# A change to a kernel

A Trainium2 kernel in Tile. Each change is traced through the code before it is run; then its result is given, and at the end why.

## The inputs

From the reference program:

~~~python
D_MODEL = 1024
BATCH = 1
SEQ = 128
DEPTH = 2
DEC_BATCH = 1
DEC_SEQ = 1024
PAST_LEN = 256
GRID_W = 64
EPS = 1e-6
NEG_INF = -1e30
BRANCH_W = D_MODEL // 2
N_BRANCH = 3
CONV_K = 3
NA_HEADS = 8
NA_HD = BRANCH_W // NA_HEADS
WIN_R = 8
WIN_C = 16
QCB = 16
KC = 2 * WIN_C
NCB = GRID_W // QCB
ATT_BLOCK = 128
GLA_HEADS = 4
GLA_DV = BRANCH_W // GLA_HEADS
GLA_DK = GLA_DV // 2
GLA_KW = GLA_HEADS * GLA_DK
GLA_RANK = 16
GLA_TAU = 16.0
GLA_CHUNK = 64
ROPE_BASE = 10000.0
SPLIT_SIZES = (BRANCH_W, BRANCH_W, BRANCH_W, BRANCH_W,
               BRANCH_W, BRANCH_W, BRANCH_W, BRANCH_W,
               GLA_KW, GLA_KW, BRANCH_W, BRANCH_W, GLA_RANK, GLA_RANK)
D_IN = sum(SPLIT_SIZES)
SPLIT_IDX = tuple(int(i) for i in np.cumsum(SPLIT_SIZES)[:-1])
kernel_name = 'hybrid_conv_natten_gla_diffusion_step'
_first_inputs = setup_inputs
_narrow_inputs = setup_inputs
~~~

The reference program's inputs, by name, type and shape:

~~~text
x_prompt: float32 [1, 128, 1024]
x_sample: float32 [1, 1024, 1024]
c: float32 [1, 1024]
cache_k: float32 [1, 2, 8, 256, 64]
cache_v: float32 [1, 2, 8, 256, 64]
state_fwd: float32 [1, 2, 4, 64, 128]
state_bwd: float32 [1, 2, 4, 64, 128]
c_ctx: float32 [1024]
norm_w: float32 [2, 1024]
w_ada: float32 [2, 1024, 3072]
b_ada: float32 [2, 3072]
w_in: float32 [2, 1024, 5664]
conv_w: float32 [2, 3, 512]
q_norm_w: float32 [2, 64]
k_norm_w: float32 [2, 64]
rpb: float32 [2, 8, 15, 31]
w_alpha: float32 [2, 2, 16, 256]
b_alpha: float32 [2, 2, 256]
gla_norm_w: float32 [2, 128]
w_branch: float32 [2, 3, 512, 1024]
w_gate: float32 [2, 1024, 3072]
b_gate: float32 [2, 3072]
w_out: float32 [2, 1024, 1024]
~~~

## The kernel

This version passes the check below. Parts that the changes do not touch are left out, as marked.

~~~python
from contextlib import ExitStack
import concourse.bass as bass
import concourse.tile as tile
from concourse import bass_isa, mybir
from concourse._compat import with_exitstack
F32 = mybir.dt.float32
F32R = mybir.dt.float32r
I32 = mybir.dt.int32
ACTF = mybir.ActivationFunctionType
ALU = mybir.AluOpType
AX = mybir.AxisListType
PSUM = bass.MemoryType.PSUM
DRAM = bass.MemoryType.DRAM
DEPTH = 2
D = 1024
KD = 8
TP = 128
TL = 1024
T = TP + TL
NT = T // 128
NCH = 3
CH = 384
CTX = 256
NH = 8
HD = 64
BW = 512
GH = 4
DK = 64
DV = 128
EPS = 1e-6
BIG = 1e30
DMAX = 30.0
XA, BA, CA, GA, QN, KN, VN, GN, QG, KG, VG, GG, LR = (
# ... lines 34 to 40 stand in the diff
class Pace:
    def __init__(self):
        self.clock = 0.0
        self.main = 0.0
        self.later = []
        self.side = None
        self.rate = 1.0
        self.credit = 0.0
        self.busy = False
        self.draining = False
        self.n = 0
    def add(self, us):
# ... lines 53 to 57 left out
        if self.side is not None:
            self.credit += us * self.rate
            while self.side is not None and self.credit >= 1.0:
                self.credit -= 1.0
                self.step()
    def run(self, until):
        self.busy = True
        while self.later and self.later[0][0] <= until:
            self.later.pop(0)[2]()
        self.busy = False
    def defer(self, us, fn):
        self.n += 1
        self.later.append((self.clock + us, self.n, fn))
        self.later.sort(key=lambda x: x[:2])
# ... lines 72 to 80 left out
    def start(self, side, rate):
        self.side, self.rate, self.credit = side, rate, 0.0
    def drain(self):
        self.draining = True
        while self.side is not None:
            self.step()
        self.draining = False
    def wait(self, us):
        until = self.clock + us
        while self.clock < until and not self.draining:
            yield
@with_exitstack
def hybrid_step(ctx: ExitStack, tc: tile.TileContext, io: dict):
    nc = tc.nc
    act, dve, gps, pe, sp = nc.scalar, nc.vector, nc.gpsimd, nc.tensor, nc.sync
    pace = Pace()
    def pool(name, bufs=2, side="left", **kw):
        return tc.tile_pool(name=name, bufs=bufs, side=side, reuse_waits="tile", **kw)
# ... lines 99 to 103 left out
    mm = ctx.enter_context(tc.tile_pool(name="mm", bufs=2, space=PSUM))
    big = ctx.enter_context(tc.tile_pool(name="big", bufs=2, space=PSUM))
    sm = ctx.enter_context(tc.tile_pool(name="sm", bufs=2, space=PSUM))
    def mul_(out, lhsT, rhs, us, **kw):
        pe.matmul(out, lhsT, rhs, **kw)
        pace.add(us)
    def tr_(out, in_):
        pe.transpose(out, in_, ident)
        pace.add(0.11)
    def load_const(name, shape):
        t = const.tile(shape, F32, name=name)
        sp.dma_start(t, io[name])
# ... lines 116 to 119 left out
    gps.memset(mhalf, -0.5)
    def rsqrt(v, n, scale, tag):
        a = st.tile([128, n], F32, name="rs_a", tag=f"rsa{tag}")
        dve.tensor_scalar(a, v, scale, EPS, op0=ALU.mult, op1=ALU.add)
        y = st.tile([128, n], F32, name="rs_y", tag=f"rsy{tag}")
        gps.tensor_tensor(y, a, mhalf[:, 0:n], op=ALU.pow)
# ... lines 126 to 128 left out
        dve.tensor_scalar(u, u, -0.5, 1.5, op0=ALU.mult, op1=ALU.add)
# ... lines 130 to 134 left out
    def raw_w(pieces, nk):
        cols = sum(p.shape[2] for p in pieces)
        raw = wraw()
        view = raw[:, 0:nk * cols].rearrange("p (k c) -> p k c", k=nk)
        o = 0
        for p in pieces:
            sp.dma_start(view[:, :, o:o + p.shape[2]], p)
            o += p.shape[2]
        return raw, nk, nk * cols
    def split_w(raw, nk, n, lo_engine):
        view = lambda t: t[:, 0:n].rearrange("p (k c) -> p k c", k=nk)
        hi = wp.tile([128, HW_], F32R, name="whi", tag="whi")
        lo = wp.tile([128, HW_], F32R, name="wlo", tag="wlo")
        act.copy(hi[:, 0:n], raw[:, 0:n])
        lo_engine.tensor_tensor(lo[:, 0:n], raw[:, 0:n], hi[:, 0:n].bitcast(F32), op=ALU.subtract)
        return view(hi), view(lo)
    def load_w(pieces, nk, lo_engine=gps):
# ... lines 152 to 154 left out
    H = {}
    built = set()
    def ensure(t):
        while t not in built:
            pace.run(pace.later[0][0])
    def half(pieces, kh):
        return [p[:, 4 * kh:4 * kh + 4, :] for p in pieces]
    def mode_b(pieces, src, evac, ready=None):
        if ready is None:
            raws = [raw_w(half(pieces, kh), 4) for kh in range(2)]
            ready = split_w(*raws[0], gps), raws[1]
        halves = ready[0], split_w(*ready[1], dve)
        cols = halves[0][0].shape[2]
        for t in range(NT):
            if src is H:
                ensure(t)
            c, o = divmod(t * 128, CH)
            ps = mm.tile([128, 512], F32, name="ps", tag="mm")
            n = 0
            for k in range(KD):
                wh, wl = halves[k // 4]
                hh, hl = src[c][0][:, k, o:o + 128], src[c][1][:, k, o:o + 128]
                for a, b in ((hh, wh), (hh, wl), (hl, wh)):
                    mul_(ps[:, 0:cols], a, b[:, k % 4, :], cols / 2350.0, start=n == 0, stop=n == 3 * KD - 1)
                    n += 1
            evac(t, ps)
    def mode_a(wts, src, nk, c):
        wh, wl = wts
        ps = mm.tile([128, 512], F32, name="ps", tag="mm")
        n = 0
        for k in range(nk):
            hh, hl = src[c][0][:, k, :], src[c][1][:, k, :]
# ... lines 187 to 202 left out
        ps = sm.tile([128, 512], F32, name="psm", tag="sm")
# ... lines 204 to 219 left out
    def ada_columns(l, part, ks, rows):
        ps = sm.tile([128, 512], F32, name="psm", tag="sm")
        n = ks.stop - ks.start
        pv = ps[:, 0:2 * n].rearrange("p (k s) -> p k s", s=2)
        for k in range(n):
            mul_(pv[:, k, :], rows[:, k * 128:(k + 1) * 128], C["sel"], 0.06, start=True, stop=True)
        for s in range(2):
            to = (mod_a if part else mod_b)[l][:, s, ks]
# ... lines 228 to 242 left out
                    ps = sm.tile([128, 512], F32, name="psm", tag="sm")
# ... lines 244 to 249 left out
    def new_chunk(c):
        hh = hp.tile([128, KD, CH], F32R, name="hhi", tag="hhi")
        hl = hp.tile([128, KD, CH], F32R, name="hlo", tag="hlo")
        H[c] = (hh, hl)
# ... lines 254 to 260 left out
    def h_build(l, t, xh, hpool):
# ... lines 262 to 264 left out
        ps = big.tile([128, 1024], F32, name="psb", tag="big")
        pv = ps.rearrange("p (k t) -> p k t", k=KD)
        for k in range(KD):
            tr_(pv[:, k, :], xh[:, k * 128:(k + 1) * 128])
        for kh in range(2):
            ks = slice(4 * kh, 4 * kh + 4)
            h_piece(l, t, pv[:, ks, :], ks, hpool)
    def h_piece(l, t, pv, ks, hpool):
# ... lines 273 to 276 left out
        hh, hl = H[c]
        hs = hpool.tile([128, n, 128], F32, name="hs", tag="hs", bufs=3)
        for i in range(n):
            k = ks.start + i
            if n > 2 and i == n - 1:
                dve.tensor_scalar(hs[:, i], pv[:, i], a[:, s, k:k + 1], b[:, s, k:k + 1], op0=ALU.mult, op1=ALU.add)
            else:
                act.activation(hs[:, i], pv[:, i], ACTF.Identity, scale=a[:, s, k:k + 1], bias=b[:, s, k:k + 1])
        dve.tensor_copy(hh[:, ks, o:o + 128], hs)
        (gps if n > 2 and ks.start else dve).tensor_tensor(hl[:, ks, o:o + 128], hs, hh[:, ks, o:o + 128].bitcast(F32),
                                                           op=ALU.subtract)
    def build_later(l, t, xh, hpool, stack, us):
# ... lines 289 to 292 left out
        pace.defer(us, go)
    def first_unit(ip, ia, store, pieces):
        xs, rows, box = [], {}, {}
        adaw = lambda: ia.tile([128, 1024], F32, name="adaw", tag="adaw", bufs=6)
        unit = [wview(io["w_in"], 0, VG, 256)]
# ... lines 298 to 313 left out
        def build(nb, *ts):
            ps = sm.tile([128, 512], F32, name="psm", tag="sm")
            pv = ps.rearrange("p (i k t) -> p i k t", i=2, k=2)
            for i, t in enumerate(ts):
                for k in range(2):
                    o = (2 * nb + k) * 128
                    tr_(pv[:, i, k, :], xs[t][:, o:o + 128])
            for i, t in enumerate(ts):
                h_piece(0, t, pv[:, i], slice(2 * nb, 2 * nb + 2), ip)
        def product(ps, t, k0, k1):
            c, o = divmod(t * 128, CH)
            for k in range(k0, k1):
                wh, wl = halves[k // 4]
                hh, hl = H[c][0][:, k, o:o + 128], H[c][1][:, k, o:o + 128]
                for n, (a, b) in enumerate(((hh, wh), (hh, wl), (hl, wh))):
                    mul_(ps, a, b[:, k % 4, :], 0.109, start=k == 0 and n == 0, stop=k == KD - 1 and n == 2)
        def add(nb, t):
# ... lines 331 to 333 left out
        sp.dma_start(ident, io["ident"])
        C.update({n: load_const(n, sh) for n, sh in (
            ("sel", [128, 2]), ("norm_w", [128, DEPTH, KD]), ("b_ada_c", [128, DEPTH, 2, KD]))})
        for t in range(NT):
            x = ip.tile([128, D], F32, name="xin", tag="xin", bufs=NT)
            sp.dma_start(x, xsrc(0, t))
            xs.append(x)
# ... lines 341 to 356 left out
        halves.append(split_w(*raws[1], gps))
        acc = []
        for _ in range(2):
            ps = big.tile([128, 1024], F32, name="psb", tag="big")
            acc += [ps[:, 0:256], ps[:, 512:768]]
        for _ in range(2):
            acc.append(mm.tile([128, 512], F32, name="ps", tag="mm")[:, 0:256])
        for nb in range(1, 4):
            modulation(nb)
            add(nb - 1, 0)
            add(nb - 1, 1)
            columns(nb)
            for i in range(4):
                build(nb, 2 * i, 2 * i + 1)
                add(nb - 1, 2 + i)
# ... lines 372 to 374 left out
        ready = split_w(*raws[0], gps), raws[1]
        for t in range(NT):
            built.add(t)
            if t < len(acc):
                add(3, t)
                store(t, acc[t])
            else:
                ps = mm.tile([128, 512], F32, name="ps", tag="mm")
                product(ps[:, 0:256], t, 0, KD)
                store(t, ps)
        return ready
    def late_consts():
        c = {n: load_const(n, sh) for n, sh in (
            ("selb", [128, 2, 128]), ("tri", [128, 2, 130]), ("gmask", [128, 2, 128]), ("ropec", [128, 8, 64]), ("ropes", [128, 8, 64]),
            ("amask", [128, 1]), ("bmul", [48, 32]), ("badd", [48, 32]), ("q_norm_w", [128, DEPTH]), ("k_norm_w", [128, DEPTH]),
            ("gla_norm_w", [128, DEPTH]), ("conv_w", [128, DEPTH, 4, 3]), ("b_gate", [128, DEPTH, 24]))}
        dve.tensor_scalar(c["q_norm_w"], c["q_norm_w"], -(HD ** -0.5), None, op0=ALU.mult)
        for n in ("gla_norm_w", "conv_w", "b_gate"):
            dve.tensor_scalar(c[n], c[n], 0.5, None, op0=ALU.mult)
        return c
    def dtile(name, shape, l):
        return dr.tile(shape, F32, name=name, tag=f"{name}{l}")
    class Scratch:
        def __init__(self, l):
# ... lines 399 to 406 stand in the diff
            self.oid = dtile("oid", [T, BW], l)
            self.ord = dtile("ord", [T, BW], l)
            self.qtd = dtile("qtd", [8, 128, BW], l)
            self.ond = dtile("ond", [BW, T], l)
            self.ogd = dtile("ogd", [BW, T], l)
            self.yd = [dtile(f"y{b}d", [BW, T], l) for b in range(3)]
            self.t2d = dtile("t2d", [48, NH * 15 * 32], l)
    def layer(l):
        d = Scratch(l)
        win = lambda c0, n: wview(io["w_in"], l, c0, n)
        fw_stack = ExitStack()
        fw = fw_stack.enter_context(pool(f"fw_{l}"))
        s1_stack = ExitStack()
        with ExitStack() as s0_stack:
            projections(l, d, win, s1_stack, s0_stack, fw)
        main_us = 52.0 + 188.0 + 47.0 + (19.0 if l + 1 < DEPTH else 8.0)
        extras = []
        def extra():
            while extras:
                try:
                    next(extras[0])
                    return
                except StopIteration:
                    extras.pop(0)
# ... lines 431 to 437 stand in the diff
            s1_stack.close()
            pace.start(side(), RATE_G)
        pace.defer(14.0, begin)
        with pool(f"vp_{l}") as vp:
            values(l, d, win, vp)
        cv_stack = ExitStack()
        cvp = cv_stack.enter_context(pool(f"cv_{l}"))
        extras = [adaln(l, 2, cvp, wraw)]
        if l + 1 < DEPTH:
            extras += [adaln(l + 1, 0, cvp, wraw), adaln(l + 1, 1, cvp, wraw)]
        for m in range(4):
            conv(l, m, win, fw, cvp, d.yd[0], extra)
        for m in range(4):
            gated(l, m, win, fw, "y1", "th", GG, d.ogd, keep(d.yd[2]), extra)
        while extras:
            extra()
        pace.drain()
        cv_stack.close()
        fw_stack.close()
        merge_out(l, d, win)
    def rope_store(l, d, fw, off):
        def evac(t, ps):
            out = fw.tile([128, 256], F32, name="ro", tag="y1")
            dst = d.qkd[t * 128:(t + 1) * 128, off:off + 256]
            if t == 0:
                act.copy(out, ps[:, 0:256])
                sp.dma_start(dst, out)
                return
            t1 = fw.tile([128, 256], F32, name="rp1", tag="th")
            dve.tensor_tensor(t1.rearrange("p (h e) -> p h e", h=GH), ps[:, 0:256].rearrange("p (h e) -> p h e", h=GH),
                              C["ropec"][:, t - 1, :].unsqueeze(1).to_broadcast([128, GH, DK]), op=ALU.mult)
            ov = out.rearrange("p (h g s i) -> p h g s i", h=GH, s=2, i=16)
            xv = ps[:, 0:256].rearrange("p (h g s i) -> p h g s i", h=GH, s=2, i=16)
            sv = C["ropes"][:, t - 1, :].rearrange("p (g s i) -> p g s i", s=2, i=16)
            for s in range(2):
                dve.tensor_tensor(ov[:, :, :, s, :], xv[:, :, :, 1 - s, :],
                                  sv[:, :, s, :].unsqueeze(1).to_broadcast([128, GH, 2, 16]), op=ALU.mult)
            gps.tensor_tensor(out, out, t1, op=ALU.add)
            sp.dma_start(dst, out)
# ... lines 477 to 488 stand in the diff
            if tt == 0:
# ... lines 490 to 498 stand in the diff
    def alpha_weights(l, s0):
        raw = s0.tile([98, BW], F32, name="walr", bufs=1)
        hi = s0.tile([98, BW], F32R, name="walh", bufs=1)
        out = s0.tile([98, BW], F32R, name="wal3", bufs=1)
        sp.dma_start(raw, io["w_alpha"][l])
        act.copy(hi, raw)
        dve.scalar_tensor_tensor(out, hi.bitcast(F32), C["amask"][0:98, :], raw, op0=ALU.mult, op1=ALU.subtract)
        return out
    def projections(l, d, win, s_stack, s0_stack, fw):
        vp = s0_stack.enter_context(pool(f"vg_{l}"))
        store = store_unit(l, d.vgd, 0, vp)
        unit = [win(VG + 256, 256), win(LR, 32)]
        ready = None
        if l == 0:
            E = mybir.EngineType
            with tc.manual_schedule(engines={E.Activation, E.DVE, E.Pool, E.SP}), ExitStack() as ph:
                ready = first_unit(ph.enter_context(pool("ip", 2, "right")), ph.enter_context(pool("ia", 2, "right")),
                                   store, unit)
            tc.no_sync_barrier()
        else:
            mode_b([win(VG, 256)], H, store)
# ... lines 520 to 522 left out
        gps.memset(lr3[:, :, 96:98].bitcast(F32), -1.0)
        wal3 = alpha_weights(l, s0)
        inner = store_unit(l, d.vgd, 256, vp)
        def evac_vl(t, ps):
            inner(t, ps)
            dve.tensor_copy(lr[:, t, :], ps[:, 256:288])
            if t % 3 == 2:
                r = slice(t - 2, t + 1)
                act.mul(lr3[:, r, 0:32], lr[:, r, :], -1.0)
                act.mul(lr3[:, r, 32:64], lr[:, r, :], -1.0)
                dve.scalar_tensor_tensor(lr3[:, r, 64:96], lr[:, r, :], -1.0, lr3[:, r, 0:32].bitcast(F32),
                                         op0=ALU.mult, op1=ALU.subtract)
        mode_b(unit, H, evac_vl, ready)
        decay = {}
        def lr_t(t):
            ps = sm.tile([128, 512], F32, name="psm", tag="sm")
            tr_(ps[0:98, 0:128], lr3[:, t, :].bitcast(F32))
# ... lines 540 to 542 left out
        def lr_z(t):
            c, tt = divmod(t, 3)
            if tt == 0:
                decay["ez"] = s0.tile([128, 3, BW], F32, name="ez", tag="ez", bufs=1)
                decay["zm"] = s0.tile([128, 3, BW], F32, name="zm", tag="zm", bufs=1)
            ez, zm = decay["ez"], decay["zm"]
            ps = sm.tile([128, 512], F32, name="psm", tag="sm")
            mul_(ps, decay[t], wal3, 0.218, start=True, stop=True)
            act.activation(ez[:, tt, :], ps, ACTF.Abs)
            dve.tensor_scalar(zm[:, tt, :], ps, 0.0, None, op0=ALU.min)
            if tt == 2:
                act.activation(ez, ez, ACTF.Exp, scale=-1.0)
                act.activation(ez, ez, ACTF.Ln, bias=1.0)
                gps.tensor_tensor(zm, zm, ez, op=ALU.subtract)
                sp.dma_start(d.lad[c * CH:(c + 1) * CH, :].rearrange("(t p) c -> p t c", p=128), zm)
        for t in range(NT):
            pace.defer(1.0 + 6.0 * t, lambda t=t: lr_t(t))
            pace.defer(4.0 + 6.0 * t, lambda t=t: lr_z(t))
        for s, c0 in enumerate((QG, KG)):
            mode_b([win(c0, 256)], H, rope_store(l, d, fw, 256 * s))
# ... lines 563 to 565 left out
        kwb = s1.tile([128, HD], F32, name="kwb", bufs=1)
        sp.dma_start(kwb, io["k_norm_row"][l:l + 1, :].to_broadcast([128, HD]))
        def qk_unit(c0, u, w, cache):
            box = {}
            def pair(ku, c, pr):
                ps2 = sm.tile([128, 512], F32, name="psm", tag="sm")
                for t3 in range(3):
                    tr_(ps2[:, t3 * 128:(t3 + 1) * 128], ku[:, t3, pr * 128:(pr + 1) * 128])
                hi = s1.tile([128, CH], F32R, name="qhi", tag="qhi", bufs=3)
                lo = s1.tile([128, CH], F32R, name="qlo", tag="qlo", bufs=3)
                f0 = (4 * u + 2 * pr) * HD
                if cache is not None:
                    act.activation(hi, ps2[:, 0:CH], ACTF.Identity, scale=w[:, l:l + 1])
                    dve.scalar_tensor_tensor(lo, ps2[:, 0:CH], w[:, l:l + 1], hi.bitcast(F32),
                                             op0=ALU.mult, op1=ALU.subtract)
                    for s, x in ((0, hi), (1, lo)):
                        sp.dma_start(d.kd[s, f0:f0 + 128, c * CH:(c + 1) * CH], x.bitcast(F32))
                    return
                qf = s1.tile([128, CH], F32, name="qf", tag="qf", bufs=1)
                o = 0 if c else TP
                r = CH * c // 64 - 2 if c else 0
                n = (CH - o) // 64
                if c == 0:
                    act.activation(qf[:, 0:TP], ps2[:, 0:TP], ACTF.Identity, scale=w[:, l:l + 1])
# ... lines 590 to 593 left out
                dve.tensor_tensor(lo, qf, hi.bitcast(F32), op=ALU.subtract)
                for s, x in ((0, hi), (1, lo)):
                    if c == 0:
                        sp.dma_start(d.qpd[s, f0:f0 + 128, :], x[:, 0:TP].bitcast(F32))
                    sp.dma_start(d.qld[f0:f0 + 128, 4 * s:4 * s + 4, 16 * r:16 * (r + n)],
                                 x[:, o:].rearrange("p (j x) -> p j x", j=4).bitcast(F32))
            def evac(t, ps):
                c, tt = divmod(t, 3)
                if tt == 0:
                    box[0] = s1.tile([128, 3, 256], F32, name="ku", tag="ku", bufs=4)
                ku = box[0]
                act.copy(ku[:, tt, :], ps[:, 0:256])
                if tt < 2:
                    return
                sq = s1.tile([128, 3, 256], F32, name="sq", tag="sq")
                act.activation(sq, ku, ACTF.Square)
                red = st.tile([128, 12], F32, name="red")
                dve.tensor_reduce(red, sq.rearrange("p t (h d) -> p (t h) d", d=HD), axis=AX.X, op=ALU.add)
                r = rsqrt(red, 12, 1.0 / HD, "q")
                kv = ku.rearrange("p t (h d) -> p (t h) d", d=HD)
                dve.tensor_tensor(kv, kv, r.unsqueeze(2).to_broadcast([128, 12, HD]), op=ALU.mult)
                if cache is not None and c == 0:
                    kc = s1.tile([128, 4, HD], F32, name="kc", bufs=1)
                    dve.tensor_tensor(kc, ku[:, 0, :].rearrange("p (h d) -> p h d", d=HD),
                                      kwb.unsqueeze(1).to_broadcast([128, 4, HD]), op=ALU.mult)
                    sp.dma_start(cache[0, l, 4 * u:4 * u + 4].rearrange("h t d -> t h d"), kc)
                for pr in range(2):
                    pace.defer(10.0 + 1.5 * pr, lambda pr=pr: pair(ku, c, pr))
            mode_b([win(c0 + u * 256, 256)], H, evac)
        def ctx_keys(tt):
            ck = s1.tile([128, NH, HD], F32, name="ck", tag="ck", bufs=1)
            sp.dma_start(ck, io["cache_k"][0, l, :, tt * 128:(tt + 1) * 128, :].rearrange("h t d -> t h d"))
            def go():
                ps2 = sm.tile([128, 512], F32, name="psm", tag="sm")
                for pr in range(4):
                    tr_(ps2[:, pr * 128:(pr + 1) * 128], ck.rearrange("p h d -> p (h d)")[:, pr * 128:(pr + 1) * 128])
                hi = s1.tile([128, 4, 128], F32R, name="ckhi", tag="ckhi", bufs=1)
                lo = s1.tile([128, 4, 128], F32R, name="cklo", tag="cklo", bufs=1)
                pv = ps2.rearrange("p (r t) -> p r t", r=4)
                act.copy(hi, pv)
                dve.tensor_tensor(lo, pv, hi.bitcast(F32), op=ALU.subtract)
                for s, src in ((0, hi), (1, lo)):
                    sp.dma_start(d.kd[s, :, T + tt * 128:T + (tt + 1) * 128].rearrange("(r p) t -> p r t", p=128),
                                 src.bitcast(F32))
            pace.defer(10.0, go)
        for u in range(2):
            ctx_keys(u)
            qk_unit(KN, u, C["k_norm_w"], io["new_k"])
        for u in range(2):
            qk_unit(QN, u, C["q_norm_w"], None)
    def score_bias(l, d, s1):
        rp = io["rpb"][l:l + 1, :]
        for h in range(0, NH, 2):
            tw = s1.tile([48, 30, 32], F32, name="tw", bufs=1)
            tb = s1.tile([48, 30, 32], F32, name="tb", bufs=1)
            for j in range(3):
                src = bass.AP(tensor=rp.tensor, offset=rp.offset + 8 * j + h * 960, ap=[[1, 16], [64, 30], [1, 32]])
                sp.dma_start(tw[16 * j:16 * j + 16], src)
            dve.tensor_tensor(tb, tw[:, :, ::-1], C["bmul"].unsqueeze(1).to_broadcast([48, 30, 32]), op=ALU.mult)
            gps.tensor_tensor(tb, tb, C["badd"].unsqueeze(1).to_broadcast([48, 30, 32]), op=ALU.add)
            sp.dma_start(d.t2d[:, h * 480:(h + 2) * 480], tb.rearrange("p a b -> p (a b)"))
# ... lines 655 to 726 stand in the diff
            if bias is None:
                dve.tensor_reduce(mn, ps[:, 0:n], axis=AX.X, op=ALU.min)
                act.activation(p[:, 0:n], ps[:, 0:n], ACTF.Exp, bias=mn, scale=-1.0, accum_out=sums)
# ... lines 730 to 791 stand in the diff
        ph = ExitStack()
        g0 = ph.enter_context(pool(f"g0_{l}", 1, "right"))
        su = g0.tile([128, 8, BW], F32, name="su")
        al = g0.tile([128, NT, GH, 2], F32, name="al")
        fl = g0.tile([128, NT, GH, 2], F32, name="fl")
        dec = g0.tile([128, NT, GH], F32, name="dec")
        p1 = ExitStack()
        g1 = p1.enter_context(pool(f"g1_{l}", 2, "right"))
        state = {}
        loaded = {}
        def load(c):
# ... lines 803 to 805 left out
            qk1 = g1.tile([128, BW], F32, name="qk1", tag="qk1")
            la = g1.tile([128, GH, 2, DK], F32, name="la", tag="la")
            vg = g1.tile([128, BW], F32, name="vg", tag="vg", bufs=4)
# ... lines 809 to 812 left out
        def stage_a(c):
            qk1, la, vg = loaded.pop(c)
            qk = g1.tile([128, 2 * GH, 2, DK], F32, name="qk", tag="qk", bufs=1)
            gps.tensor_copy(qk, qk1.rearrange("p (h d) -> p h d", d=DK).unsqueeze(2).to_broadcast([128, 2 * GH, 2, DK]))
            dp = big.tile([128, 1024], F32, name="psb", tag="big")
            d4 = dp.rearrange("p (b x) -> p b x", b=2)[:, :, 0:264].rearrange("p b (h x) -> p b h x", x=132)
            for h in range(GH):
                for s in range(2):
                    mul_(d4[64 * s:64 * s + 64, h // 2, h % 2, 0:130], la[:, h, s, :], C["tri"][:, s, :], 0.141,
                         start=True, stop=True, tile_position=(0, 64 * s))
# ... lines 823 to 827 left out
            gps.tensor_copy(al[:, c], e1[:, :, 128:130])
            gps.tensor_tensor(dec[:, c], al[:, c, :, 0], al[:, c, :, 1], op=ALU.mult)
            yield
            tp_ = big.tile([128, 1024], F32, name="psb", tag="big")
            tv = tp_.rearrange("p (s h t) -> p s h t", s=2, h=GH)
            for s in range(2):
                for h in range(GH):
                    tr_(tv[:, s, h, :], qk[:, s * GH + h].rearrange("p s d -> p (s d)"))
            qt = g1.tile([128, GH, 128], F32, name="gqt", tag="gqt")
            kt = g1.tile([128, GH, 128], F32, name="gkt", tag="gkt")
            dve.scalar_tensor_tensor(qt, tv[:, 0], DK ** -0.5, e1[:, :, 0:128], op0=ALU.mult, op1=ALU.mult)
            dve.tensor_tensor(kt, tv[:, 1], e2, op=ALU.mult)
            if c:
                sp.dma_start(d.qtd[c - 1], qt.rearrange("p h t -> p (h t)"))
            state[c] = (qt, kt, vg)
            yield
        def stage_b(c):
            qt, kt, vg = state[c]
            ap_ = big.tile([128, 1024], F32, name="psb", tag="big")
            av = ap_.rearrange("p (s h t) -> p s h t", s=2, h=GH)
            for s in range(2):
                r0 = 64 * s
                for h in range(GH):
                    mul_(av[:, s, h, :], kt[r0:r0 + 64, h, :], qt[r0:r0 + 64, h, :], 0.218, start=True, stop=True)
# ... lines 852 to 854 left out
            gps.tensor_tensor(am[:, 0], am[:, 0], am[:, 1], op=ALU.add)
            yield
            kp = sm.tile([128, 512], F32, name="psm", tag="sm")
            for h in range(GH):
                tr_(kp[:, h * 128:(h + 1) * 128], kt[:, h, :])
            ktok = g1.tile([128, BW], F32, name="ktok", tag="ktok")
            act.copy(ktok, kp)
            state[c] = (am, ktok, vg)
            yield
        def stage_c(c):
            am, ktok, vg = state.pop(c)
            up = sm.tile([128, 512], F32, name="psm", tag="sm")
            for h in range(GH):
                mul_(up[:, h * 128:(h + 1) * 128], ktok[:, h * 128:(h + 1) * 128], vg[:, h * 128:(h + 1) * 128], 0.218,
                     start=True, stop=True)
            if c == 0:
                sn = g1.tile([128, GH, DV], F32, name="sn", tag="gqt")
                dve.tensor_tensor(sn, up.rearrange("p (h v) -> p h v", h=GH),
                                  al[:, 0, :, 1:2].to_broadcast([128, GH, DV]), op=ALU.mult)
                sp.dma_start(io["new_sf"][0, l].rearrange("h k v -> k h v"), sn[0:64])
                sp.dma_start(io["new_sb"][0, l].rearrange("h k v -> k h v"), sn[64:128])
            else:
                dve.tensor_tensor(su[:, c - 1, :].rearrange("p (h v) -> p h v", h=GH), up.rearrange("p (h v) -> p h v", h=GH),
                                  al[:, c, :, 1:2].to_broadcast([128, GH, DV]), op=ALU.mult)
            yield
            opp = sm.tile([128, 512], F32, name="psm", tag="sm")
            for h in range(GH):
                mul_(opp[:, h * 128:(h + 1) * 128], am[:, 0, h, :], vg[:, h * 128:(h + 1) * 128], 0.218, start=True, stop=True)
            oi = g1.tile([128, BW], F32, name="oi", tag="oi", bufs=1)
            act.copy(oi, opp)
            sp.dma_start(d.oid[c * 128:(c + 1) * 128, :], oi)
            yield
        load(0)
        load(1)
        yield from pace.wait(6.0)
        for c in range(NT + 2):
            if c < NT:
                yield from stage_a(c)
                load(c + 2)
            if 1 <= c <= NT:
                yield from stage_b(c - 1)
            if c >= 2:
                yield from stage_c(c - 2)
# ... lines 898 to 900 left out
        gps.partition_all_reduce(fa, fm, 128, bass_isa.ReduceOp.max)
# ... lines 902 to 904 left out
        sp.dma_start(S[0:64], io["state_fwd"][0, l].rearrange("h k v -> k h v"))
        sp.dma_start(S[64:128], io["state_bwd"][0, l].rearrange("h k v -> k h v"))
        for i in range(8):
            nS = g1.tile([128, GH, DV], F32, name="gs", tag=("qk1", "la")[i % 2])
            for s, c in ((0, i), (1, 7 - i)):
                r = slice(64 * s, 64 * s + 64)
                u = su[r, c, :].rearrange("p (h v) -> p h v", h=GH)
                if i < 7:
                    for h in range(GH):
                        dve.scalar_tensor_tensor(nS[r, h], S[r, h], dec[r, c + 1, h:h + 1], u[:, h], op0=ALU.mult, op1=ALU.add)
                if s:
                    gps.tensor_tensor(u, S[r], al[r, c + 1, :, 0:1].to_broadcast([64, GH, DV]), op=ALU.mult)
                else:
                    for h in range(GH):
                        act.mul(u[:, h], S[r, h], al[r, c + 1, h, 0:1])
# ... lines 920 to 930 left out
        O = []
# ... lines 932 to 935 left out
        yield from pace.wait(20.0)
        for c in range(1, NT):
            load_q(c + 2)
            qt, o = qts[c], O[c // 3][:, c % 3, :]
            opp = sm.tile([128, 512], F32, name="psm", tag="sm")
# ... lines 941 to 957 left out
        yield from pace.wait(16.0)
        for c, o3 in enumerate(O):
            for h in range(GH):
                ps2 = sm.tile([128, 512], F32, name="psm", tag="sm")
# ... lines 962 to 1002 left out
                    ps = sm.tile([128, 512], F32, name="psm", tag="sm")
# ... lines 1004 to 1053 left out
        act.activation(th, ps, ACTF.Tanh, scale=0.5)
        dve.scalar_tensor_tensor(th, th, 1.0, ps, op0=ALU.add, op1=ALU.mult)
        gps.tensor_tensor(th, th, y1, op=ALU.mult)
# ... lines 1057 to 1069 left out
    def merge_out(l, d, win):
# ... lines 1071 to 1073 left out
        M = {}
        def split_m(c, ks):
            hh, hl = M[c]
            act.copy(hh[:, ks], mv[c][:, ks])
            dve.tensor_tensor(hl[:, ks], mv[c][:, ks], hh[:, ks].bitcast(F32), op=ALU.subtract)
        with ExitStack() as p1:
            yp = p1.enter_context(pool(f"yp_{l}", 3))
            for b in (0, 2, 1):
# ... lines 1082 to 1084 left out
                    Y[c] = [yp.tile([128, 4, CH], F32R, name=f"y{x}", tag=f"y{x}", bufs=3) for x in "hl"]
# ... lines 1086 to 1098 left out
                for m in range(KD):
# ... lines 1100 to 1102 left out
                    for c in range(NCH):
# ... lines 1104 to 1107 left out
                        if last and m == KD - 1:
                            hh = hp.tile([128, KD, CH], F32R, name="hhi", tag="hhi")
                            hl = hp.tile([128, KD, CH], F32R, name="hlo", tag="hlo")
# ... lines 1111 to 1139 left out
        for u in range(4):
            def evac(t, ps):
                cs = slice(u * 256, (u + 1) * 256)
                tmp = op.tile([128, 256], F32, name="otmp", tag="otmp", bufs=4)
                act.copy(tmp, ps[:, 0:256])
                dve.tensor_tensor(tmp, tmp, gb[:, 0 if t == 0 else 1, cs], op=ALU.mult)
                gps.tensor_tensor(X[t][:, cs], X[t][:, cs], tmp, op=ALU.add)
                if u < 3:
                    return
                if l + 1 < DEPTH:
                    sp.dma_start(xd[t], X[t])
                    xh = h_stats(X[t], op)
                    build_later(l + 1, t, xh, hw, ph, 10.0)
                else:
                    sp.dma_start(xout(t), X[t])
# ... lines 1155 to 1171 left out
def _constants():
# ... lines 1173 to 1195 left out
    rs = np.stack([-sin, sin], 2).reshape(TL, 64)
# ... lines 1197 to 1234 left out
def kernel(**inputs):
# ... lines 1236 to 1239 left out
    io = {k: nc.dram_tensor(f"in_{k}", v.shape, mybir.dt.from_np(v.dtype), kind="ExternalInput").ap()
          for k, v in arrays.items()}
    for k, shape in _OUTS:
        io[k] = nc.dram_tensor(f"out_{k}", shape, F32, kind="ExternalOutput").ap()
# ... lines 1244 to 1247 left out
~~~

## The check

Each version is built for the chip and then run in the instruction-level simulator with its race detector on. The run must end, and the outputs must be finite and agree with the reference within bounds. A version can fail by a data race, a semaphore race, a deadlock, NaN or inf, wrong values, a read of memory that it has not written, or a refusal by the build. The simulator fills memory that was never written with NaN and refuses most reads of bytes that still belong to an earlier tile. Tile gives a tile its slot at its first write; tiles of one tag take their slots in the order in which the code first writes them, while other ready work may be reordered; a deadlock over slots is found when the kernel is built.

## Change 1, to the kernel above

~~~diff
--- before.py
+++ after.py
@@ -34,7 +34,7 @@
     0, 512, 1024, 1536, 2048, 2560, 3072, 3584, 4096, 4352, 4608, 5120, 5632)
 KCS = (0, 8, 24, 32)
 JT = (0, 1, 1, 2)
-BIAS_W = 1920
+BIAS_W = 1664
 BIAS_AT = ((0, 0), (384, 1), (1024, 1))
 HW_ = 1152
 RATE_G = 0.8
@@ -399,8 +399,8 @@
             self.qpd = dtile("qpd", [2, BW, TP], l)
             self.qld = dtile("qld", [BW, 8, 256], l)
             self.kd = dtile("kd", [2, BW, T + CTX], l)
-            self.vd = dtile("vd", [T, BW], l)
-            self.vw = dtile("vw", [4, 16, 32 * BW], l)
+            self.vd = dtile("vd", [T, 2 * BW], l)
+            self.vw = dtile("vw", [4, 16, 64 * BW], l)
             self.qkd = dtile("qkd", [T, BW], l)
             self.vgd = dtile("vgd", [T, BW], l)
             self.lad = dtile("lad", [T, BW], l)
@@ -431,7 +431,7 @@
         def side():
             yield from gla(l, d)
             left = main0 + main_us - pace.main
-            pace.rate = 3 * NH * 9 / max(left - 20.0, 40.0)
+            pace.rate = NH * 23 / max(left - 20.0, 40.0)
             yield from attention(l, d)
         main0 = pace.main
         def begin():
@@ -477,12 +477,26 @@
         return evac
     def values(l, d, win, vp):
         for u in range(2):
-            mode_b([win(VN + u * 256, 256)], H, store_unit(l, d.vd, u * 256, vp, io["new_v"], u))
+            mode_b([win(VN + u * 256, 256)], H, split_values(l, d, vp, u))
         for j in range(4):
             a = d.vd[TP + KCS[j]:TP + KCS[j] + 1, :]
-            src = bass.AP(tensor=a.tensor, offset=a.offset, ap=[[64 * BW, 16], [1, 32 * BW]])
+            src = bass.AP(tensor=a.tensor, offset=a.offset, ap=[[128 * BW, 16], [1, 64 * BW]])
             sp.dma_start(d.vw[j], src)
-    def store_unit(l, dst, off, vp, cache=None, u=0):
+    def split_values(l, d, vp, u):
+        def evac(t, ps):
+            vs = vp.tile([128, 4, 2, HD], F32R, name="vs", tag="vs", bufs=3)
+            pv = ps[:, 0:256].rearrange("p (h d) -> p h d", d=HD)
+            act.copy(vs[:, :, 0, :], pv)
+            dve.tensor_tensor(vs[:, :, 1, :], pv, vs[:, :, 0, :].bitcast(F32), op=ALU.subtract)
+            if t == 0:
+                vc = vp.tile([128, 256], F32, name="vc", bufs=1)
+                act.copy(vc, ps[:, 0:256])
+                sp.dma_start(io["new_v"][0, l, 4 * u:4 * u + 4].rearrange("h t d -> t h d"),
+                             vc.rearrange("p (h d) -> p h d", d=HD))
+            sp.dma_start(d.vd[t * 128:(t + 1) * 128, u * 512:(u + 1) * 512],
+                         vs.rearrange("p h s d -> p (h s d)").bitcast(F32))
+        return evac
+    def store_unit(l, dst, off, vp):
         box = {}
         def evac(t, ps):
             c, tt = divmod(t, 3)
@@ -490,9 +504,6 @@
                 box[0] = vp.tile([128, 3, 256], F32, name="vs", tag="vs")
             vs = box[0]
             act.copy(vs[:, tt, :], ps[:, 0:256])
-            if cache is not None and t == 0:
-                sp.dma_start(cache[0, l, 4 * u:4 * u + 4].rearrange("h t d -> t h d"),
-                             vs[:, 0, :].rearrange("p (h d) -> p h d", d=HD))
             if tt == 2:
                 sp.dma_start(dst[c * CH:(c + 1) * CH, off:off + 256].rearrange("(t p) c -> p t c", p=128), vs)
         return evac
@@ -655,72 +666,77 @@
     def attention(l, d):
         ph = ExitStack()
         a1 = ph.enter_context(pool(f"a1_{l}", 2, "right"))
-        head, group = {}, {}
+        keys, cvals, pairs, state = {}, {}, {}, {}
         bts = [a1.tile([128, BIAS_W], F32, name="bt", tag=f"bt{g}", bufs=1) for g in range(2)]
         for bt in bts:
             gps.memset(bt, BIG)
             for b0 in (384, 1024):
                 gps.memset(bt[:, b0:b0 + 256], 0.0)
-        def load_bias(h, g):
+        def load_bias(h, k):
             tw = NH * 480
-            for r in range(8):
-                rs = min(max(8 * g + r - 4, 0), 8)
-                w0, d0 = (rs - 4 * g) * 32, rs - (8 * g + r) + 7
-                a = d.t2d[0:1, h * 480 + d0 * 32:h * 480 + d0 * 32 + 1]
-                sp.dma_start(bts[g][16 * r:16 * r + 16].rearrange("p (j x) -> p j x", j=3)[:, :, w0:w0 + 256],
-                             bass.AP(tensor=a.tensor, offset=a.offset, ap=[[tw, 16], [16 * tw, 3], [1, 256]]))
+            for g, runs in ((0, ((0, 5), (5, 1), (6, 1), (7, 1))), (1, ((0, 1), (1, 1), (2, 1), (3, 1), (4, 4)))):
+                for r, n in runs:
+                    rs = min(max(8 * g + r - 4, 0), 8)
+                    w0, d0 = (rs - 4 * g) * 32 + 640 * k, rs - (8 * g + r) + 7
+                    o = 16 * k * tw + h * 480 + d0 * 32
+                    a = d.t2d[0:1, 0:1]
+                    sp.dma_start(bts[g][16 * r:16 * (r + n), w0:w0 + 256],
+                                 bass.AP(tensor=a.tensor, offset=a.offset + o, ap=[[-32, n], [tw, 16], [1, 256]]))
         def load_keys(h):
             kt = a1.tile([128, T + CTX], F32, name="kt", tag="kt")
             for p in range(2):
                 sp.dma_start(kt[64 * p:64 * p + 64, :], d.kd[p, h * HD:h * HD + HD, :])
-            return kt.bitcast(F32R)
-        def load_values(h):
-            f0 = h * HD
-            vt = a1.tile([128, 19, HD], F32, name="vt", tag="vt")
-            sp.dma_start(vt[:, 0:16, :], bass.AP(tensor=d.vw.tensor, offset=d.vw.offset + f0,
-                                                 ap=[[BW, 128], [128 * BW, 16], [1, HD]]))
-            sp.dma_start(vt[:, 16:18, :], io["cache_v"][0, l, h].rearrange("(t p) d -> p t d", p=128))
-            sp.dma_start(vt[:, 18, :], d.vd[0:TP, f0:f0 + HD])
-            return vt
-        def load_group(h, g):
-            f0 = h * HD
-            load_bias(h, g)
-            qt = a1.tile([128, 2, 4, 128], F32, name="qt", tag="qt")
+            keys[h] = kt.bitcast(F32R)
+        def load_context(h):
+            qp = a1.tile([128, 2, TP], F32, name="qp", tag="qp", bufs=1)
             for p in range(2):
-                sp.dma_start(qt[64 * p:64 * p + 64].rearrange("p s j x -> p (s j) x"),
-                             d.qld[f0:f0 + HD, :, 128 * g:128 * g + 128])
-            ot = a1.tile([64, 8, 64], F32, name="ot", tag="ot", bufs=1)
-            return bts[g], qt.bitcast(F32R), ot
+                sp.dma_start(qp[64 * p:64 * p + 64], d.qpd[:, h * HD:h * HD + HD, :].rearrange("s f t -> f s t"))
+            raw = a1.tile([128, 2, HD], F32, name="vraw", tag="vraw", bufs=1)
+            sp.dma_start(raw, io["cache_v"][0, l, h].rearrange("(t p) d -> p t d", p=128))
+            vc = a1.tile([128, 2, 2, HD], F32R, name="vc", tag="vc")
+            act.copy(vc[:, :, 0, :], raw)
+            gps.tensor_tensor(vc[:, :, 1, :], raw, vc[:, :, 0, :].bitcast(F32), op=ALU.subtract)
+            vn = a1.tile([128, 128], F32, name="vn", tag="vn")
+            sp.dma_start(vn, d.vd[0:TP, h * 128:(h + 1) * 128])
+            cvals[h] = qp.bitcast(F32R), vc.rearrange("p t s d -> p t (s d)"), vn.bitcast(F32R)
+        def load_pair(h, j):
+            qt = a1.tile([128, 2, 256], F32, name="qt", tag="qt")
+            for p in range(2):
+                sp.dma_start(qt[64 * p:64 * p + 64],
+                             d.qld[h * HD:h * HD + HD].rearrange("f (s j) x -> f s j x", s=2)[:, :, j, :])
+            vt = a1.tile([128, 4, 128], F32, name="vt", tag="vt", bufs=3)
+            sp.dma_start(vt, bass.AP(tensor=d.vw.tensor, offset=d.vw[j:j + 1, 0:1, 0:1].offset + h * 128,
+                                     ap=[[2 * BW, 128], [256 * BW, 4], [1, 128]]))
+            pairs[h, j] = qt.bitcast(F32R), vt.bitcast(F32R)
+        def ahead(n):
+            if n >= len(items):
+                return
+            h, g, j = items[n]
+            if g < 0:
+                load_keys(h)
+                load_context(h)
+            elif g == 0:
+                load_pair(h, j)
         def stage_a(i):
             h, g, j = items[i]
-            s = {}
+            kr = keys[h]
+            ps = big.tile([128, 1024], F32, name="psb", tag="big")
             if g < 0:
-                if h:
-                    head[h] = load_keys(h), load_values(h)
-                kr, _ = head[h]
-                qp = a1.tile([128, 2, TP], F32, name="qp", tag="qp", bufs=1)
-                for p in range(2):
-                    sp.dma_start(qp[64 * p:64 * p + 64], d.qpd[:, h * HD:h * HD + HD, :].rearrange("s f t -> f s t"))
-                qr = qp.bitcast(F32R)
-                ps = big.tile([128, 1024], F32, name="psb", tag="big")
+                qr = cvals[h][0]
                 for x in range(2):
                     mul_(ps[:, 0:TP], qr[:, x, :], kr[:, 0:TP], 0.107, start=x == 0, stop=x == 1)
                 lo, n, bias = 0, TP, None
             else:
-                kr, _ = head[h]
-                if j == 0 and i > 1:
-                    group[h, g] = load_group(h, g)
-                bt, qr, _ = group[h, g]
+                qr = pairs[h, j][0][:, :, 128 * g:128 * g + 128]
                 klat = kr[:, TP:T].rearrange("p (r c) -> p r c", c=64)
                 b0, form = BIAS_AT[JT[j]]
                 wo, co, lo = (128, 512, 128) if form == 0 else (512, 256, 256)
-                ps = big.tile([128, 1024], F32, name="psb", tag="big")
                 for x in range(2):
-                    mul_(ps[:, wo:wo + 384], qr[:, x, j, :], klat[:, 4 * g:4 * g + 12, KCS[j]:KCS[j] + 32], 0.163,
+                    mul_(ps[:, wo:wo + 384], qr[:, x, :], klat[:, 4 * g:4 * g + 12, KCS[j]:KCS[j] + 32], 0.163,
                          start=x == 0, stop=x == 1)
                 for x in range(2):
-                    mul_(ps[:, co:co + 256], qr[:, x, j, :], kr[:, T:T + CTX], 0.109, start=x == 0, stop=x == 1)
-                n, bias = 640, bt[:, b0:b0 + 640]
+                    mul_(ps[:, co:co + 256], qr[:, x, :], kr[:, T:T + CTX], 0.109, start=x == 0, stop=x == 1)
+                n, bias = 640, bts[g][:, b0:b0 + 640]
             p = a1.tile([128, 640], F32, name="prob", tag="prob")
             mn = st.tile([128, 1], F32, name="mn", bufs=3)
             sums = st.tile([128, 1], F32, name="sums", bufs=3)
@@ -730,62 +746,90 @@
             else:
                 dve.tensor_tensor_reduce(p[:, 0:n], ps[:, lo:lo + n], bias, 1.0, 3e38, ALU.add, ALU.min, mn)
                 act.activation(p[:, 0:n], p[:, 0:n], ACTF.Exp, bias=mn, scale=-1.0, accum_out=sums)
+                if g == 1 and j != 1 and h + 1 < NH:
+                    load_bias(h + 1, JT[j])
             rs = st.tile([128, 1], F32, name="rsum", bufs=3)
             dve.reciprocal(rs, sums)
             dve.tensor_scalar(p[:, 0:n], p[:, 0:n], rs, None, op0=ALU.mult)
-            state[i] = [p, n]
+            state[i] = p
         def stage_b(i):
-            p, n = state[i]
+            h, g, j = items[i]
+            p = state.pop(i)
             ps = big.tile([128, 1024], F32, name="psb", tag="big")
-            for b in range(n // 128):
-                tr_(ps[:, b * 128:(b + 1) * 128], p[:, b * 128:(b + 1) * 128])
-            pt = a1.tile([128, 640], F32, name="probt", tag="probt")
-            act.copy(pt[:, 0:n], ps[:, 0:n])
-            state[i] = pt
-        def stage_c(i):
-            h, g, j = items[i]
+            if g < 0:
+                tr_(ps[:, 0:128], p[:, 0:128])
+                pt = [a1.tile([128, 128], F32R, name=f"pc{x}", tag=f"pc{x}", bufs=1) for x in "hl"]
+                src, to = ps[:, 0:128], [x for x in pt]
+            else:
+                win0, ctx0 = (0, 3) if BIAS_AT[JT[j]][1] == 0 else (2, 0)
+                order = [win0, win0 + 1, win0 + 2]
+                order = order + [ctx0, ctx0 + 1] if g == 0 else order[0:2] + [ctx0, ctx0 + 1] + order[2:]
+                for b, x in enumerate(order):
+                    tr_(ps[:, b * 128:(b + 1) * 128], p[:, x * 128:(x + 1) * 128])
+                if g == 0:
+                    state[h, j] = [a1.tile([128, 5, 256], F32R, name=f"pt{x}", tag=f"pt{x}", bufs=1) for x in "hl"]
+                pt = state[h, j]
+                src = ps[:, 0:640].rearrange("p (b q) -> p b q", q=128)
+                to = [x[:, :, 128 * g:128 * g + 128] for x in pt]
+            act.copy(to[0], src)
+            dve.tensor_tensor(to[1], src, to[0].bitcast(F32), op=ALU.subtract)
+            if g < 0:
+                state[h, -1] = pt
+        def combine(out, pv, n, view):
+            act.mul(out, view(pv[64:128, 0:n]), 0.5)
+            dve.scalar_tensor_tensor(out, view(pv[0:64, 0:n]), 0.5, out, op0=ALU.mult, op1=ALU.add)
+        def stage_c(h, j):
             f0 = h * HD
-            _, vt = head[h]
-            pt = state.pop(i)
-            if g < 0:
-                pv = sm.tile([128, 512], F32, name="psm", tag="sm")
-                mul_(pv[0:64, 0:128], vt[:, 18, :], pt[:, 0:128], 0.214, start=True, stop=True)
+            pt = state.pop((h, j))
+            pv = sm.tile([128, 512], F32, name="psm", tag="sm")
+            if j < 0:
+                vn = cvals[h][2]
+                for x in range(2):
+                    mul_(pv[:, 0:128], vn, pt[x], 0.109, start=x == 0, stop=x == 1)
                 op = a1.tile([64, TP], F32, name="op", tag="op", bufs=1)
-                act.mul(op, pv[0:64, 0:128], 0.5)
+                combine(op, pv, 128, lambda x: x)
                 sp.dma_start(d.ond[f0:f0 + HD, 0:TP], op)
                 return
-            _, _, ot = group[h, g]
-            slots = [4 * j + g + x for x in range(3)]
-            order = slots + [16, 17] if BIAS_AT[JT[j]][1] == 0 else [16, 17] + slots
-            if j % 2 == 0:
-                state["pv"] = sm.tile([128, 512], F32, name="psm", tag="sm")
-            pv = state["pv"]
-            q0 = 64 * (j % 2)
-            for x, sl in enumerate(order):
-                mul_(pv[q0:q0 + 64, 0:128], vt[:, sl, :], pt[:, x * 128:(x + 1) * 128], 0.141,
-                     start=x == 0, stop=x == 4, tile_position=(0, q0))
-            if j % 2 == 1:
-                for jj in (j - 1, j):
-                    act.mul(ot[:, :, 16 * jj:16 * jj + 16],
-                            pv[64 * (jj % 2):64 * (jj % 2) + 64, 0:128].rearrange("p (r c) -> p r c", c=16), 0.5)
+            vt, vc = pairs[h, j][1], cvals[h][1]
+            flat = [x.rearrange("p b q -> p (b q)") for x in pt]
+            both = [(vc[:, 0, :], 3), (vc[:, 1, :], 4), (vt[:, 1, :], 1), (vt[:, 2, :], 2)]
+            for n, (v, b) in enumerate(both):
+                for x in range(2):
+                    mul_(pv[:, 0:256], v, flat[x][:, 256 * b - 128:256 * b + 128], 0.12,
+                         start=n == 0 and x == 0, stop=n == 3 and x == 1)
+                if n == 0:
+                    for g, (w, o) in enumerate(((vt[:, 0, :], 0), (vt[:, 3, :], 1152))):
+                        for x in range(2):
+                            mul_(pv[:, 128 - 128 * g:256 - 128 * g], w, flat[x][:, o:o + 128], 0.109, start=False, stop=False)
+            if j == 0:
+                state["ot"] = a1.tile([64, 16, 64], F32, name="ot", tag="ot", bufs=1)
+            ot = state["ot"]
+            combine(ot[:, :, 16 * j:16 * j + 16], pv, 256, lambda x: x.rearrange("p (r c) -> p r c", c=16))
             if j == 3:
-                sp.dma_start(d.ond[f0:f0 + HD, TP + 512 * g:TP + 512 * (g + 1)], ot.rearrange("p r c -> p (r c)"))
-        state = {}
-        items = [(h, g, j) for h in range(NH) for g, j in [(-1, 0)] + [(g, j) for g in range(2) for j in range(4)]]
+                for g in range(2):
+                    sp.dma_start(d.ond[f0:f0 + HD, TP + 512 * g:TP + 512 * (g + 1)],
+                                 ot[:, 8 - 8 * g:16 - 8 * g].rearrange("p r c -> p (r c)"))
+        items = [(h, g, j) for h in range(NH) for g, j in [(-1, -1)] + [(g, j) for j in range(4) for g in range(2)]]
         n = len(items)
-        keys = load_keys(0)
-        group[0, 0] = load_group(0, 0)
-        head[0] = keys, load_values(0)
+        for k in range(3):
+            load_bias(0, k)
+        for i in range(2):
+            ahead(i)
         yield from pace.wait(16.0)
-        for i in range(n + 2):
+        ready = []
+        for i in range(n + 3):
+            ahead(i + 2)
             if i < n:
                 stage_a(i)
                 yield
+            if ready:
+                stage_c(*ready.pop())
+                yield
             if 1 <= i <= n:
                 stage_b(i - 1)
-                yield
-            if i >= 2:
-                stage_c(i - 2)
+                h, g, j = items[i - 1]
+                if g != 0:
+                    ready.append((h, j))
                 yield
         ph.close()
     def gla(l, d):
~~~

### Trace

1. Hunks, in order.
 - `BIAS_W` goes from 1920 to 1664: the width of tags `bt0`, `bt1`.
 - `vd` becomes [T, 1024] and `vw` [4, 16, 32768], in DRAM.
 - `pace.rate` gets a new constant.
 - `values` uses the new `split_values`: tag `vs` (3 bufs, F32R) and `vc` (1 buf). The `vw` copy has doubled strides.
 - `store_unit` loses its cache arguments and its `new_v` DMA.
 - `attention` is rebuilt: per-window bias reloads, `load_context`, `load_pair`, tags `qp, vraw, vc, vn, qt, vt, pc*, pt*, ot`, stages a/b/c and a new item order.

2. Does 1664 columns hold the bias? `BIAS_AT` reads 640 columns at 0, 384 and 1024, so the last read ends at 1664. Context zeros lie at 384:640 and 1024:1280; windows start at 0, 640 and 1280, which is `640 * k`. The old 1920 came only from the three-way `rearrange` by 640. For g=0, rs runs 0,0,0,0,0,1,2,3; for g=1, rs-4 runs 0,1,2,3,4,4,4,4. The largest `w0` is 128+1280, and 256 more gives 1664. It fits exactly.

3. Do the runs give the old sources? For g=0, r=0..4: rs=0 and d0=7-r, so each further r subtracts 32 elements, as `[-32, n]` does. For g=1, r=4..7: rs=8 and d0=8-(8+r)+7=7-r, the same step. The lowest d0 is 0 at r=7, so no address falls under the head's 480 columns. Row term `16 * k * tw` with `[tw, 16]` reads rows 16k..16k+15 of 48. Destination partition 16(r+i)+q matches source order (i, q).

4. Is that DMA legal? The destination is `bts[g][16 * r:16 * (r + n), w0:w0 + 256]`, shape [16n, 256]; the source is [n, 16, 256]. Element counts agree (n=5: 20480) and destination partitions come from dim 0 alone, as the Trainium skill's SBUF page requires. Elsewhere the DMAs give both sides equal shapes. The Trainium skill does not say that the ranks must match, so this stays a residual risk, not a fault.

5. When is bias overwritten? `load_bias(h + 1, JT[j])` runs at g=1 for j=0, 2, 3, giving k=0, 1, 2. Window 1 serves j=1 and j=2; skipping j=1 keeps it until both groups of j=2 have read it. The call follows the `tensor_tensor_reduce` that reads `bts[1]`, and g=0 of the same j came one item before. Tile orders the DMA write after those reads. Window columns outside each row's 256 stay BIG because their positions do not depend on h.

6. Values. `vs` is [128, 4, 2, 64], flattened to 512 columns per unit; head h starts at u*512+(h%4)*128 = 128h. `act.copy` writes the high part, DVE the remainder from one PSUM input. `new_v` now comes from `vc`, a full F32 copy at t=0, so the removed cache DMA is replaced. The visible `store_unit` callers pass four arguments.

7. `vw` copy: 64 tokens × 1024 = 65536 = `128 * BW`; 32 tokens × 1024 = 32768 = `64 * BW`. For j=3 the last row ends at token 32+960+32=1024, inside the latent part. The 128 KiB run divides evenly, so the descriptor-count hazard of odd long rows in the Trainium skill's DMA page does not arise. `load_pair` steps 1024 per key and 131072 = `256 * BW` per slot; four slots make 524288 = 16×32768. In bounds.

8. Scores. The `qld` view picks s*4+j and gives [64, 2, 256] against `qt[64 * p:64 * p + 64]`; columns 128g are rows 8g..8g+7. Form 0 fills PSUM 128:512 and 512:768; form 1 fills 256:512 and 512:896. No matmul crosses a 512-column bank.

9. Are the transposed blocks paired correctly? In g=0, blocks 0..4 hold w0,w1,w2,c0,c1. In g=1 they hold w0,w1,c0,c1,w2, where w0 is slot 1. Slice `256 * b - 128:256 * b + 128` joins block b-1 of g=1 with block b of g=0. b=3 gives c0 with c0, b=4 c1 with c1, b=1 slot 1 with slot 1, b=2 slot 2 with slot 2. Left over are flat 0:128 (g=0, slot 0, output 128:256) and 1152:1280 (block 4 of g=1, slot 3, output 0:128). Both are what the inner loop uses. Thus g=1 lies in rows 0..7 of `ot` and g=0 in 8..15, and the store takes `8 - 8 * g:16 - 8 * g`. Correct.

10. Does accumulation survive in `pv`? The only start is n=0, x=0 over all 256 columns; it sets the bits for all 128 partitions. The half-width matmuls with `start=False` then add, and later full-width ones add too, stop at the end. No other start hits that bank. Output partitions 0:64 hold V-high, 64:128 V-low; both probability parts are multiplied with each. `combine` scales each half by 0.5 and adds: ACT reads 64:128 into partitions 0:64, a shift the old `act.mul` also made, and DVE has one PSUM input and one SBUF input. The Trainium skill's two-PSUM-input fault is not touched.

11. Slot order. Items 0..4 are (0,-1,-1),(0,0,0),(0,1,0),(0,0,1),(0,1,1). Item k has stage_b at i=k+1 and, for g≠0, stage_c at i=k+2 ahead of stage_b(k+1).
 - `pt` has one slot: (0,0) is consumed at i=4 before stage_b(3) in that trip writes (0,1).
 - `qt`, two slots: pair 2 loads at i=3, after stage_a(1) and (2).
 - `vt`, three slots: pair 3 loads at i=5; pair 0 is last read at i=4.
 - `kt`: head 1 loads at i=7, head 2 at i=16; head 0 ends at i=8.
 - `qp`, one slot: reloaded at i=7, read at i=0.
 - `vc`, `vn`: two slots, head 2 at i=16, head 0 finished at i=10.
 - Last: n=72, stage_b(71) at i=72, stage_c at i=73; the loop reaches 74.
 Every reuse has its readers earlier in code order, so no slot cycle appears.

12. Are all bytes written before their reads? `kt` both halves, `vn`, `vt` and `qt` fully by DMA; `pt` g=0 half at stage_b(k), g=1 half at stage_b(k+1); `ot` all four 16-column strips before j=3 stores. `state[i]` uses integers, `state[h, j]` tuples, so keys do not collide.

13. Space in bytes per partition for `a1`. Old: 15360+11264+9728+8192+2048+1024+5120+5120+512=58368. New: 13312+11264+1024+512+2048+1024+4096+6144+5120+1024+10240+512+4096=60416. Growth is 2048, and 1024 in `vp`. The total over all pools cannot be formed since pool lines are left out.

14. Weighing. No certain fault was found. The riskiest new access is the shared `flat[x][:, 256 * b - 128:256 * b + 128]`, closed by `order[0:2] + [ctx0, ctx0 + 1] + order[2:]`. Remaining doubts are the unequal ranks in `load_bias` and 2 KiB of SBUF growth; both would be build refusals. The forecast is a pass.

Verdict before the run: it passes the check (chance of passing: 77 in 100).

### Result

The version was refused by the build.

~~~text
ValueError: I-6030: neuron-cc cannot compile the DMA traced at kernel.py:683. Its source access pattern on t2d_115 is [[-32, 5], [3840, 16], [1, 256]] ([step, count] in elements, after Bass reshaped it to match the other side), starting at element 224. Dim 0 has a step of -32, and only a later dim may step backwards through DRAM. Issue one DMA for each step of dim 0, or copy in forward order and reorder afterwards (a matmul with a flipped identity reverses the partitions of finite values).
  line 1290, in kernel: r = run_bass_kernel_spmd(nc, [{f"in_{k}": v for k, v in arrays.items()}], core_ids=[0])
~~~

## Trying a fix

The build refuses a source pattern on `t2d_115`: `[[-32, 5], [3840, 16], [1, 256]]`, starting at element 224. In `load_bias`, -32 is the written row step, 5 comes from `(0, 5)`, 3840 is `tw = NH * 480`, and 224 is `d0 * 32` with d0=7, h=0 and k=0. So the first DMA of g=0 is the one named. The change merged rows whose `rs` is equal into runs, and each further row starts 32 elements lower, which makes the outermost DRAM dim step backwards. The run `(4, 4)` of g=1 has the same slip; runs of one row have no real step. The repair has to supply every row's start separately, as the message advises. Reversing the stored table instead would alter `score_bias` and every reader. The per-window reload stays. The printed `::-1` in `score_bias` is a compute read from SBUF.

~~~diff
--- before.py
+++ after.py
@@ -675,12 +675,12 @@
         def load_bias(h, k):
             tw = NH * 480
-            for g, runs in ((0, ((0, 5), (5, 1), (6, 1), (7, 1))), (1, ((0, 1), (1, 1), (2, 1), (3, 1), (4, 4)))):
-                for r, n in runs:
+            for g in range(2):
+                for r in range(8):
                     rs = min(max(8 * g + r - 4, 0), 8)
                     w0, d0 = (rs - 4 * g) * 32 + 640 * k, rs - (8 * g + r) + 7
                     o = 16 * k * tw + h * 480 + d0 * 32
                     a = d.t2d[0:1, 0:1]
-                    sp.dma_start(bts[g][16 * r:16 * (r + n), w0:w0 + 256],
-                                 bass.AP(tensor=a.tensor, offset=a.offset + o, ap=[[-32, n], [tw, 16], [1, 256]]))
+                    sp.dma_start(bts[g][16 * r:16 * r + 16, w0:w0 + 256],
+                                 bass.AP(tensor=a.tensor, offset=a.offset + o, ap=[[tw, 16], [1, 256]]))
         def load_keys(h):
             kt = a1.tile([128, T + CTX], F32, name="kt", tag="kt")
~~~

Each source is now `[[tw, 16], [1, 256]]`, all steps forward, with both sides [16, 256], and the 16 starts per window equal those of the merged runs. DMAs per head for the bias rise from 27 to 48, on disjoint bytes, with the same reads before them. No tile grows. The refusal may have hidden a later one. Slots and accumulation recount clean, so a pass is likelier. Chance of passing: 77 in 100.

The patched version passed the check.

The run confirms that per-row sources with forward steps are accepted, that the cause was right, and that the refusal hid no second fault; the patched version was not run on a chip. The patch cures the fault for the check. Separate row starts are one of the two repairs that the message names, the other being a copy in forward order that is reordered afterwards, so the try's "has to" is too strong. The patch gives up the merging of rows into runs, so a head's bias takes 48 DMAs where the kernel before the change took 16, and keeps the reload per window and the narrower `BIAS_W`.

## Why change 1 failed

The rule comes from the build's message: in a DRAM access pattern only a later dim may step backwards, so dim 0 may not step backwards even when every address is in bounds. Before the change `load_bias` issued one DMA for each `r`, from `[[tw, 16], [16 * tw, 3], [1, 256]]`, whose steps are all positive. No pattern then spanned two rows, which kept these lines legal.

On a chip. The build refuses this version, so no program exists and nothing reaches a chip.

The trace in hindsight. Step 3 met the fault and accepted it: "each further r subtracts 32 elements, as `[-32, n]` does". It showed that the addresses were right and in bounds, and did not ask whether a DMA may step backwards in dim 0.

Step 4, headed "Is that DMA legal?", compared element counts and worried about unequal ranks. Ranks were not the complaint: the message says that Bass reshaped the source to match the other side. The patch gives both sides two dims, so its pass does not test unequal ranks. Step 14 kept that reason and added SBUF growth; the patched version keeps every tile size and was built, so the growth fits.

The diff showed the signal: the removed source began `[tw, 16]` with no negative step, while the new one puts a negative step in the outermost dim. That change of sign was the property to test on its own.

The byte sums in step 13 and the slot order in step 11 recount correctly.

To carry over. When a change merges several DMAs into one hand-built DRAM source pattern, check the sign of each step as well as the addresses: the build refuses a backward step in dim 0.
